# A change to a kernel

A Trainium2 kernel in Tile for eight cores. Each change is traced through the code before it is run; then its result is given, and at the end why.

## The inputs

From the reference program:

~~~python
D_MODEL = 2048
BATCH = 1
SEQ = 256
DEPTH = 1
FOX_HEADS = 8
FOX_HEAD_DIM = 128
FOX_WIDTH = FOX_HEADS * FOX_HEAD_DIM
NSA_HEADS = 8
NSA_KV_GROUPS = 2
NSA_HPG = NSA_HEADS // NSA_KV_GROUPS
NSA_QK_DIM = 192
NSA_V_DIM = 128
NSA_WIDTH = NSA_HEADS * NSA_V_DIM
CMP_BLOCK = 32
CMP_STRIDE = 16
CMP_HIDDEN = 256
SEL_BLOCK = 64
SEL_TOPK = 16
SEL_LOCAL = 2
FORCE_SCORE = 1.0e4
WINDOW = 512
Q_BLOCK = 128
SEL_Q_CHUNK = 32
KV_K = NSA_KV_GROUPS * NSA_QK_DIM
KV_V = NSA_KV_GROUPS * NSA_V_DIM
D_FF = -(-(8 * D_MODEL) // (3 * 256)) * 256
RMS_EPS = 1e-6
IN_SPLITS = (FOX_WIDTH, FOX_WIDTH, FOX_WIDTH, FOX_HEADS,
             NSA_HEADS * NSA_QK_DIM, KV_K, KV_V, KV_K, KV_V, KV_K, KV_V,
             3 * NSA_HEADS, D_MODEL, D_MODEL)
D_IN = sum(IN_SPLITS)
kernel_name = "hybrid_fox_nsa_gated_parallel_block"
~~~

The reference program's inputs, by name, type and shape, before any split over the cores:

~~~text
x: bfloat16 [1, 256, 2048]
norm_attn: bfloat16 [1, 2048]
w_in: bfloat16 [1, 2048, 10656]
fox_f_bias: bfloat16 [1, 8]
fox_q_gain: bfloat16 [1, 128]
fox_k_gain: bfloat16 [1, 128]
nsa_q_gain: bfloat16 [1, 192]
nsa_kc_gain: bfloat16 [1, 192]
nsa_ks_gain: bfloat16 [1, 192]
nsa_kw_gain: bfloat16 [1, 192]
cmp_pe_k: bfloat16 [1, 32, 192]
cmp_w1_k: bfloat16 [1, 6144, 256]
cmp_w2_k: bfloat16 [1, 256, 192]
cmp_pe_v: bfloat16 [1, 32, 128]
cmp_w1_v: bfloat16 [1, 4096, 256]
cmp_w2_v: bfloat16 [1, 256, 128]
w_up_fox: bfloat16 [1, 1024, 2048]
w_up_nsa: bfloat16 [1, 1024, 2048]
w_out: bfloat16 [1, 2048, 2048]
norm_ffn: bfloat16 [1, 2048]
w_ffn_gate: bfloat16 [1, 2048, 5632]
w_ffn_up: bfloat16 [1, 2048, 5632]
w_ffn_down: bfloat16 [1, 5632, 2048]
~~~

## The kernel

This version passes the check below. Parts that the changes do not touch are left out, as marked.

~~~python
import ml_dtypes
import numpy as np
from concourse import bass, mybir
BF = mybir.dt.bfloat16
F32 = mybir.dt.float32
F16 = mybir.dt.float16
ALU = mybir.AluOpType
ACT = mybir.ActivationFunctionType
AX = mybir.AxisListType
GROUPS = [list(range(8))]
ALL = ("core_a", "core_b", "hbm")
NEG = -1.0e30
EPS = 1e-6
C_ID, C_U, C_FM, C_N0, C_N1, C_CB, C_W = 0, 128, 384, 512, 640, 896, 928
def input_shard_spec():
    return {
        "cmp_w1_k": (None, ALL, None),
        "cmp_w1_v": (None, ALL, None),
        "cmp_pe_k": (None, ALL, None),
        "cmp_pe_v": (None, ALL, None),
        "w_up_fox": (None, None, ALL),
        "w_up_nsa": (None, None, ALL),
# ... lines 23 to 28 left out
def _constants():
# ... lines 30 to 38 left out
    for h in range(8):
# ... lines 40 to 43 left out
        for t in range(2):
# ... lines 45 to 47 left out
            c[h, :, C_CB + t * 16 + 15] = NEG * 1.0e-5
    return c.astype(ml_dtypes.bfloat16)
def kernel(tc, ins, outs):
    nc = tc.nc
    V, S, G, PE = nc.vector, nc.scalar, nc.gpsimd, nc.tensor
    pid_sp, pid_s, pid_g = nc.sync.partition_id(), S.partition_id(), G.partition_id()
    const_d = nc.inline_tensor(_constants(), name="blk_consts")
    w_in = ins["w_in"][0].rearrange("(k p) c -> p k c", p=128)
# ... lines 56 to 58 left out
    SYNC = mybir.DependencyInfo(mybir.DependencyClass.Sync, mybir.DependencyReason.DATA)
    def load(dst, src, depth=3, after=None):
        i = nc.sync.dma_start(out=dst, in_=src)
        if len(loads) >= depth:
            tc.add_manual_dep(i.ins, loads[-depth].ins.name, SYNC, reason="load pacing")
        if after is not None:
            tc.add_manual_dep(i.ins, after.ins.name, SYNC, reason="exchange first")
        loads.append(i)
        return i
    with (
        tc.sbuf_pool(name="wts", bufs=1) as wp,
        tc.sbuf_pool(name="sb", bufs=1) as sb,
        tc.sbuf_pool(name="tmp", bufs=2) as tp,
        tc.psum_pool(name="pt", bufs=2) as pt,
        tc.psum_pool(name="pm", bufs=6) as pm,
        tc.manual_schedule(),
    ):
        rx1 = sb.tile([128, 12288], BF, name="rx1")
        kvall = sb.tile([128, 2, 8, 243], F16, name="kvall")
        parts = rx1[:, 4096:6144].bitcast(F32).rearrange("p (r c) -> p r c", r=8)
        oall = rx1[:, 8192:12288].rearrange("p (t r m q) -> p t r m q", t=2, r=8, m=2)
        hall = rx1[:, :].rearrange("p (i r t) -> p i r t", i=6, r=8)
        rx2 = sb.tile([128, 4096], BF, name="rx2")
        mall = rx2[:, :].rearrange("p (t r m q) -> p t r m q", t=2, r=8, m=2)
        yall = rx2[:, :].rearrange("p (t r c) -> p t r c", t=2, r=8)
        xall = sb.tile([128, 2, 8, 2, 128], BF, name="xall")
        ssall = sb.tile([8, 256], F32, name="ssall")
        ar = [wp.tile([128, n], BF, name=f"ar{i}") for i, n in enumerate([8192, 8192, 8192])]
# ... lines 87 to 89 left out
        w_q0 = wp.tile([128, 8, 256], BF, name="w_vm")
# ... lines 91 to 93 left out
        w1v = ar[2][:, 4096:5120].rearrange("p (j c) -> p j c", j=4)
        w2k = ar[2][:, 5120:5504].rearrange("p (m c) -> p m c", m=2)
        w2v = ar[2][:, 5504:5760].rearrange("p (m c) -> p m c", m=2)
        sg_t = sb.tile([128, 1040], F32, name="sg")
        sg = sg_t[:, 0:1024].rearrange("p (m c t) -> p m c t", m=2, c=2)
        fxs = sg_t[:].bitcast(F16).rearrange("p (r q) -> p r q", r=8)
        fxr = rx1[:, 0:2080].bitcast(F16).rearrange("p (r q) -> p r q", r=8)
        wd_t = [wp.tile([128, 8, 256], BF, name=f"wd{i}") for i in range(6)]
        w_up = wd_t[4:6]
        idt = sb.tile([128, 128], BF, name="idt")
        S.dma_start(out=idt[:], in_=const_d[0, :, C_ID:C_ID + 128])
        graw = sb.tile([16, 128], BF, name="graw")
        S.dma_start(out=graw[:], in_=ins["norm_attn"][0].rearrange("(k p) -> k p", p=128))
# ... lines 107 to 109 left out
        for h in range(2):
            load(w_kv[:, 8 * h:8 * h + 8, :], w_in[:, 8 * h:8 * h + 8, bass.ds(4616 + pid_sp * 243, 256)])
        cst = sb.tile([128, C_W], BF, name="cst")
        S.dma_start(out=cst[:], in_=const_d[bass.ds(pid_s, 1), :, :].rearrange("o p c -> (o p) c"))
        grow = sb.tile([24, 128], BF, name="grow")
        G.memset(grow[:], 0.0)
        for nme, r0 in [("fox_q_gain", 0), ("fox_k_gain", 1)]:
            G.dma_start(out=grow[r0:r0 + 1, :], in_=ins[nme][:, :])
        perow = sb.tile([16, 128], BF, name="perow")
        G.memset(perow[:], 0.0)
        G.dma_start(out=perow[0:8, 0:96], in_=ins["cmp_pe_k"][0].rearrange("j (h d) -> (j h) d", h=2))
        G.dma_start(out=perow[8:12, :], in_=ins["cmp_pe_v"][0])
        for n, nme in enumerate(["nsa_q_gain", "nsa_kc_gain", "nsa_ks_gain", "nsa_kw_gain"]):
            G.dma_start(out=grow[2 + 2 * n:4 + 2 * n, 0:96], in_=ins[nme][0].rearrange("(h d) -> h d", h=2))
        G.dma_start(out=grow[10:12, :], in_=ins["norm_ffn"][0].rearrange("(h d) -> h d", h=2))
        fb = sb.tile([128, 8], BF, name="fb")
        G.dma_start(out=fb[:], in_=ins["fox_f_bias"][0].partition_broadcast(128))
        def load_wg(m, after=None):
            for h in range(2):
                load(wd_t[2 * m + h][:], w_in[:, 8 * h:8 * h + 8, bass.ds(6560 + m * 2048 + pid_sp * 256, 256)], after=after if h == 0 else None)
        for h in range(2):
            load(w_f[:, 8 * h:8 * h + 8, :], w_in[:, 8 * h:8 * h + 8, bass.ds(pid_sp * 384, 392)])
        load(w_q[0], w_in[:, 0:8, bass.ds(3080 + pid_sp * 192, 256)])
        ident = idt[:]
        G.memset(fxs, 0.0)
        ones_b = cst[:, C_U + 128:C_U + 256]
        warm = sb.tile([128, 512], BF, name="warm")
        V.memset(warm[:], 0.0)
        ones_f = sb.tile([128, 128], F32, name="ones_f")
        V.memset(ones_f[:], 1.0)
        epsT = sb.tile([128, 1], F32, name="epsT")
        V.memset(epsT[:], EPS)
        id16 = sb.tile([128, 128], F16, name="id16")
        V.tensor_copy(id16[:], ident)
        def rsqrt(out, ssq, n):
            l = tp.tile(list(out.shape), F32, name="rs_l")
            S.activation(l[:], ssq, ACT.Ln, scale=1.0 / n, bias=epsT[0:out.shape[0], :])
            S.activation(out, l[:], ACT.Exp, scale=-0.5)
        wps = pm.tile([128, 512], F32, name="mps")
        def keep_warm(n):
            for _ in range(n):
                PE.matmul(wps[:], warm[:, 0:128], warm[:], start=True, stop=True)
        keep_warm(14)
        r = sb.tile([128, 2], F32, name="r")
        gT = sb.tile([128, 16], F32, name="gT")
        xh = wp.tile([128, 2, 2048], F16, name="w_o")
        xT = sb.tile([128, 16, 256], F16, name="xT")
        xjunk = xT[:, 0:4, :].rearrange("p k t -> p (k t)")
        sa = [sb.tile([128, 1], F32, name=f"sa{t}") for t in range(2)]
        sv = [sb.tile([128, 1], F32, name=f"sv{t}") for t in range(2)]
# ... lines 160 to 170 left out
        pid_v = V.partition_id()
        gps = pt.tile([128, 16], BF, name="tps")
        PE.transpose(gps[:], graw[:], ident[0:16, 0:16])
        V.tensor_copy(gT[:], gps[:])
        psk = [pm.tile([128, 512], F32, name="mps") for _ in range(2)]
        xps = [(pm if kk < 3 else pt).tile([128, 4, 256], F16, name="mps" if kk < 3 else "tps") for kk in range(4)]
# ... lines 177 to 194 left out
        ) as cc:
            sems = list(cc.sems)
            def bcast(dst, src, pattern, acquire, **kw):
                s = sems.pop(0)
                kw = kw or {"repeat": pattern}
                inc = cc.remote_dma_broadcast_einops(dst, src, remote_sem=s, **kw)
                cc.wait_inc(s, inc, acquire=acquire)
            kv_sb = sb.tile([128, 2, 243], F16, name="kv_sb")
# ... lines 203 to 213 left out
            def gate_part(m, c, hf):
                if c == 0 and hf == 0:
                    gate_ps[m] = pm.tile([128, 2, 256], F32, name="mps")
                for k in range(8 * hf, 8 * hf + 8):
                    PE.matmul(gate_ps[m][:, c, :], wd_t[2 * m + k // 8][:, k % 8, c * 128:(c + 1) * 128], xT[:, k, :], start=k == 0, stop=k == 15)
            def gate_finish(m):
                zz = tp.tile([128, 2, 256], F32, name="f2", bufs=3)
                S.activation(zz[:], gate_ps[m][:], ACT.Exp, scale=-1.0)
                S.activation(zz[:], zz[:], ACT.Ln, bias=1.0)
                S.activation(sg[:, m, :, :], zz[:], ACT.Exp, scale=-1.0)
            xo = sb.tile([128, 2, 256], BF, name="xo")
            G.tensor_copy(xo[:], x_sb[:, :, bass.ds(pid_g * 256, 256)])
            id_f = sb.tile([128, 128], F32, name="id_f")
            G.tensor_copy(id_f[:], ident)
            gc_ps = pt.tile([128, 24], BF, name="tps")
            PE.transpose(gc_ps[:], grow[:], ident[0:24, 0:24])
            gc = sb.tile([128, 24], F32, name="gc")
            V.tensor_copy(gc[:], gc_ps[:])
            pe_ps = pt.tile([128, 16], BF, name="tps")
            PE.transpose(pe_ps[:], perow[:], ident[0:16, 0:16])
            peT = sb.tile([128, 16], F32, name="peT")
            V.tensor_copy(peT[:], pe_ps[:])
            gfox = sb.tile([128, 1], F32, name="gfox")
            V.scalar_tensor_tensor(gfox[:], gc[:, 0:1], 128.0 ** -0.5, gc[:, 1:2], ALU.mult, ALU.mult)
            gns = sb.tile([96, 3, 2], F32, name="gns")
            for n in range(3):
                V.scalar_tensor_tensor(gns[:, n, :], gc[0:96, 2:4], 192.0 ** -0.5, gc[0:96, 4 + 2 * n:6 + 2 * n], ALU.mult, ALU.mult)
            blk_k = sb.tile([96, 2, 4, 32], F16, name="blk_k")
            blk_v = sb.tile([128, 4, 32], F16, name="blk_v")
            G.memset(blk_k[:], 0.0)
            G.memset(blk_v[:], 0.0)
            fps = [pm.tile([128, 392], F32, name="mps") for _ in range(2)]
            def fox_proj(t, ks):
                for k in ks:
                    PE.matmul(fps[t][:], xT[:, k, t * 128:(t + 1) * 128], w_f[:, k, :], start=k == 0, stop=k == 15)
            def fox_evict(t, copy, p):
                copy(fxs[:, :, 256 + t], fps[t][:, 384:392])
                for j in range(3):
                    slot = fxs[:, bass.ds((p * 3 + j) % 8, 1), t * 128:(t + 1) * 128].rearrange("p o q -> p (o q)")
                    copy(slot, fps[t][:, j * 128:(j + 1) * 128])
                V.tensor_tensor(fxs[:, :, 258 + t], fps[t][:, 384:392], fxs[:, :, 256 + t], ALU.subtract)
            fox_proj(0, range(16))
            fox_proj(1, range(8))
            def windows(src, p):
                v = src[:, :, bass.ds(p * 4, 228)]
                return [v[:, :, j:j + 225:16] for j in range(4)]
            for h in range(2):
                ps = pt.tile([128, 2, 256], F16, name="tps")
                for g in range(2):
                    for t in range(2):
                        PE.transpose(ps[0:96, g, t * 128:(t + 1) * 128], kvf[:, t, g * 192 + h * 96:g * 192 + h * 96 + 96], id16[:])
                for j, wv in enumerate(windows(ps[0:96], pid_s if h else pid_v)):
                    dst = blk_k[:, h, j, :].rearrange("p (g i) -> p g i", g=2)[:, :, 0:15]
                    if h:
                        S.activation(dst, wv, ACT.Identity, bias=peT[0:96, 2 * j + h:2 * j + h + 1])
                    else:
                        V.tensor_scalar(dst, wv, peT[0:96, 2 * j + h:2 * j + h + 1], None, ALU.add)
            ps = pm.tile([128, 2, 256], F16, name="mps")
            for g in range(2):
                for t in range(2):
                    PE.transpose(ps[:, g, t * 128:(t + 1) * 128], kvf[:, t, 384 + g * 128:512 + g * 128], id16[:])
            for j, wv in enumerate(windows(ps, pid_v)):
                V.tensor_scalar(blk_v[:, j, :].rearrange("p (g i) -> p g i", g=2)[:, :, 0:15], wv, peT[:, 8 + j:9 + j], None, ALU.add)
            fox_proj(1, range(8, 16))
            fox_evict(0, S.copy, pid_s)
            kn = sb.tile([128, 2, 2, 192], F16, name="kn")
            ks_ss = sb.tile([128, 2, 2], F32, name="ks_ss")
            rk = sb.tile([128, 2, 2], F32, name="rk")
            vv = [kvf[:, :, bass.ds(1024 + 640 * n + (pid_g // 4) * 128, 128)] for n in range(2)]
            kk_s, kk_v = ([kvf[:, :, bass.ds(640 + 640 * n + (p // 4) * 192, 192)] for n in range(2)] for p in (pid_s, pid_v))
            for n in range(2):
                for t in range(2):
                    jk = tp.tile([128, 192], BF, name="jk")
                    S.activation(jk[:], kk_s[n][:, t, :], ACT.Square, accum_out=ks_ss[:, n, t:t + 1])
            rsqrt(rk[:], ks_ss[:], 192)
            eg = sb.tile([128, 2, 3], F32, name="eg")
            S.activation(eg[:], kvf[:, :, bass.ds(pid_s * 3 + 1920, 3)], ACT.Exp, scale=-1.0)
            fox_evict(1, V.tensor_copy, pid_v)
            bcast(fxr, fxs, None, [fxr], rearrange="R p S q -> S p R q")
            for n in range(2):
                for t in range(2):
                    V.tensor_scalar(kn[:, n, t, :], kk_v[n][:, t, :], rk[:, n, t:t + 1], None, ALU.mult)
            V.tensor_scalar(eg[:], eg[:], 1.0, None, ALU.add)
            V.reciprocal(eg[:], eg[:])
            part_sb = sb.tile([128, 4, 32], F32, name="part_sb")
            psc = pm.tile([128, 4, 32], F32, name="mps")
            for m in range(2):
                for n in range(8):
                    PE.matmul(psc[:, m, :], w1k[:, n % 2, n // 2, m:256:2], blk_k[:, n % 2, n // 2, :], start=n == 0, stop=n == 7)
            for m in range(2):
                for n in range(4):
                    PE.matmul(psc[:, 2 + m, :], w1v[:, n, m:256:2], blk_v[:, n, :], start=n == 0, stop=n == 3)
            i_part = V.tensor_copy(part_sb[:], psc[:])
            bcast(parts, part_sb[:].rearrange("p m i -> p (m i)"), "R p c -> S p R c", [parts])
            load_wg(0, after=i_part)
            load_wg(1)
            for m, nme in enumerate(["w_up_fox", "w_up_nsa"]):
                load(w_up[m][:], ins[nme][0].rearrange("(k p) c -> p k c", p=128))
            def fx(p, n):
                return fxr[:, bass.ds((p + 8 * n) // 3, 1), 0:256].rearrange("p o (t q) -> p (o t) q", t=2)
            vn = sb.tile([128, 2, 2, 128], F16, name="vn")
            for n in range(2):
                G.tensor_copy(vn[:, n, :, :], vv[n])
            fv = sb.tile([128, 2, 128], F16, name="fv")
            G.tensor_copy(fv[:], fx(pid_g, 2))
            qps = [pm.tile([128, 192], F32, name="mps") for _ in range(2)]
            def q_proj(t):
                for k in range(16):
                    PE.matmul(qps[t][:], xT[:, k, t * 128:(t + 1) * 128], w_q[k // 8][:, k % 8, 0:192], start=k == 0, stop=k == 15)
            q_proj(0)
            fss = sb.tile([128, 2, 2], F32, name="fss")
            frs = sb.tile([128, 2, 2], F32, name="frs")
            for n in range(2):
                for t in range(2):
                    jk = tp.tile([128, 192], BF, name="jk")
                    S.activation(jk[:, 0:128], fx(pid_s, n)[:, t, :], ACT.Square, accum_out=fss[:, n, t:t + 1])
            rsqrt(frs[:], fss[:], 128)
            z = sb.tile([128, 2], F32, name="z")
            V.tensor_tensor(z[:], fxr[:, 7, 256:258], fxr[:, 7, 258:260], ALU.add)
            V.tensor_tensor(z[:], z[:], fb[:, bass.ds(pid_v, 1)].to_broadcast([128, 2]), ALU.add)
            az = sb.tile([128, 2], F32, name="az")
            S.activation(az[:], z[:], ACT.Abs)
            S.activation(az[:], az[:], ACT.Exp, scale=-1.0)
            S.activation(az[:], az[:], ACT.Ln, bias=1.0)
            V.tensor_scalar(z[:], z[:], -1.0, 0.0, ALU.mult, ALU.max)
            V.tensor_tensor(z[:], z[:], az[:], ALU.add)
            zh = sb.tile([128, 2, 2], F32, name="zh")
            zhb = sb.tile([128, 2], BF, name="zhb")
            V.tensor_copy(zhb[:], z[:])
            V.tensor_copy(zh[:, 0, :], zhb[:])
            V.tensor_tensor(zh[:, 1, :], z[:], zh[:, 0, :], ALU.subtract)
            L = sb.tile([128, 2, 2, 128], BF, name="L")
            for n in range(2):
                for t in range(2):
                    (V if t == 0 else G).tensor_scalar(L[:, n, t, :], ones_b, zh[:, n, t:t + 1], None, ALU.mult)
            qss = sb.tile([128, 2], F32, name="qss")
            rq = sb.tile([128, 2], F32, name="rq")
            jk = tp.tile([128, 192], BF, name="jk")
            S.activation(jk[:], qps[0][:], ACT.Square, accum_out=qss[:, 0:1])
            q_proj(1)
            hp = sb.tile([128, 4, 15], F32, name="hp")
            pv = parts.rearrange("p r (m g i) -> p m g i r", m=4, g=2)
            V.tensor_reduce(hp[:], pv[:, :, bass.ds(pid_v // 4, 1), 0:15, :].rearrange("p m o i r -> p (m o) i r"), AX.X, ALU.add)
            eh = sb.tile([128, 4, 15], F32, name="eh")
            S.activation(eh[:], hp[:], ACT.Exp, scale=-1.0)
            S.activation(eh[:], eh[:], ACT.Ln, bias=1.0)
            S.activation(eh[:], eh[:], ACT.Exp, scale=-1.0)
            hs = sb.tile([128, 4, 15], BF, name="hs")
            jk = tp.tile([128, 192], BF, name="jk")
            S.activation(jk[:], qps[1][:], ACT.Square, accum_out=qss[:, 1:2])
            rsqrt(rq[:], qss[:], 192)
            fn = sb.tile([128, 2, 2, 128], F16, name="fn")
            for n in range(2):
                for t in range(2):
                    V.tensor_scalar(fn[:, n, t, :], fx(pid_v, n)[:, t, :], frs[:, n, t:t + 1], None, ALU.mult)
            V.tensor_tensor(hs[:], eh[:], hp[:], ALU.mult)
            qn = sb.tile([128, 2, 192], F16, name="qn")
            S.activation(qn[:, 0, :], qps[0][:], ACT.Copy, scale=rq[:, 0:1])
            V.tensor_scalar(qn[:, 1, :], qps[1][:], rq[:, 1:2], None, ALU.mult)
            fqT = sb.tile([128, 256], F16, name="fqT")
            fkT = sb.tile([128, 256], F16, name="fkT")
            fT = []
            for n in range(2):
                ps = pm.tile([128, 256], F16, name="mps")
                fT.append(ps)
                for t in range(2):
                    PE.transpose(ps[:, t * 128:(t + 1) * 128], fn[:, n, t, :], id16[:])
            S.copy(fqT[:], fT[0][:])
            V.tensor_scalar(fkT[:], fT[1][:], gfox[:], None, ALU.mult)
            knT = sb.tile([96, 2, 2, 256], F16, name="knT")
            knp = []
            for n in range(2):
                ps = pt.tile([128, 2, 256], F16, name="tps")
                knp.append(ps)
                for h in range(2):
                    for t in range(2):
                        PE.transpose(ps[0:96, h, t * 128:(t + 1) * 128], kn[:, n, t, h * 96:(h + 1) * 96], id16[:])
            for h in range(2):
                S.activation(knT[:, 1, h, :], knp[1][0:96, h, :], ACT.Copy, scale=gns[:, 2, h:h + 1])
                V.tensor_scalar(knT[:, 0, h, :], knp[0][0:96, h, :], gns[:, 1, h:h + 1], None, ALU.mult)
            nqT = sb.tile([96, 2, 256], F16, name="nqT")
# ... lines 395 to 397 left out
            def load_gu(g, hf, **kw):
                ks = slice(8 * hf, 8 * hf + 8)
                load(w_gu[:, ks, g, :], wv[g][:, ks, 0:256], **kw)
            def load_guB(g, q4, **kw):
                ks = slice(4 * q4, 4 * q4 + 4)
                load(w_guB[g][:, ks, :], wv[g][:, ks, 256:704], **kw)
            oT = sb.tile([128, 2, 2, 128], BF, name="oT")
            def fox_scores(t):
                w = 128 * (t + 1)
                ps = pm.tile([128, 512], F32, name="mps")
                PE.matmul(ps[:, 0:w], fqT[:, t * 128:(t + 1) * 128], fkT[:, 0:w], start=True, stop=False)
                PE.matmul(ps[:, t * 128:w], ident, cst[:, C_FM:C_FM + 128], start=False, stop=False)
                for n in range(2):
                    PE.matmul(ps[:, 0:w], L[:, n, 0, :], cst[:, C_U:C_U + w], start=False, stop=(t == 0 and n == 1))
                    if t == 1:
                        PE.matmul(ps[:, 128:256], L[:, n, 1, :], cst[:, C_U:C_U + 128], start=False, stop=n == 1)
                return ps[:, 0:w].rearrange("p (n w) -> p n w", n=1)
            def nsa_scores(t):
                w = 128 * (t + 1)
                ps = pm.tile([128, 2, 256], F32, name="mps")
                for n in range(2):
                    for h in range(2):
                        PE.matmul(ps[:, n, 0:w], nqT[:, h, t * 128:(t + 1) * 128], knT[:, n, h, 0:w], start=h == 0, stop=False)
                    PE.matmul(ps[:, n, 0:w], ident, cst[:, (C_N0 if t == 0 else C_N1):(C_N0 if t == 0 else C_N1) + w], start=False, stop=True)
                return ps[:, :, 0:w]
            def cmp_scores():
                ps = pm.tile([128, 2, 16], F32, name="mps")
                for t in range(2):
                    for h in range(2):
                        PE.matmul(ps[:, t, :], nqT[:, h, t * 128:(t + 1) * 128], kcT[:, h, :], start=h == 0, stop=False)
                    PE.matmul(ps[:, t, :], ident, cst[:, C_CB + 16 * t:C_CB + 16 * t + 16], start=False, stop=True)
                return ps[:]
            def sm_max(ps):
                nm = tp.tile([128, ps.shape[1]], F32, name="nm", bufs=5)
                V.tensor_reduce(nm[:], ps, AX.X, ALU.max, negate=True)
                return ps, nm
            def sm_exp(st):
                ps, nm = st
                N, w = ps.shape[1:]
                p = tp.tile([128, N, w], BF, name=f"p{N}{w}", bufs=1)
                sm = tp.tile([128, N], F32, name="sm", bufs=5)
                for n in range(N):
                    S.activation(p[:, n, :], ps[:, n, :], ACT.Exp, bias=nm[:, n:n + 1], accum_out=sm[:, n:n + 1])
                return p, sm
            def sm_norm(st, gate=None):
                p, sm = st
                V.reciprocal(sm[:], sm[:])
                for n in range(p.shape[1]):
                    if gate is None:
                        V.tensor_scalar(p[:, n, :], p[:, n, :], sm[:, n:n + 1], None, ALU.mult)
                    else:
                        V.tensor_scalar(p[:, n, :], p[:, n, :], sm[:, n:n + 1], gate[:, n:n + 1], ALU.mult, ALU.mult)
            def transposed(st, copy):
                p = st[0]
                N, w = p.shape[1:]
                nb, kk = (w + 127) // 128, min(w, 128)
                ps = pt.tile([128, N, nb, 128], BF, name="tps")
                for n in range(N):
                    for b in range(nb):
                        PE.transpose(ps[0:kk, n, b, :], p[:, n, b * 128:b * 128 + kk], ident)
                pT = tp.tile([128, N, nb, 128], BF, name=f"pT{N}{w}", bufs=1)
                copy(pT[0:kk], ps[0:kk])
                return pT
            i_o = []
            for g, hf in [(0, 0), (0, 1), (1, 0)]:
                load_gu(g, hf)
            def out_T(t, fT, nT, cT):
                po = pm.tile([128, 2, 128], F32, name="mps")
                for b in range(t + 1):
                    PE.matmul(po[:, 0, :], fv[:, b, :], fT[:, 0, b, :], start=b == 0, stop=b == t)
                for n in range(2):
                    for b in range(t + 1):
                        PE.matmul(po[:, 1, :], vn[:, n, b, :], nT[:, n, b, :], start=n + b == 0, stop=False)
                PE.matmul(po[:, 1, :], vc[:], cT[0:15, t, 0, :], start=False, stop=True)
                i_o.append(S.copy(oT[:, t], po[:]))
                bcast(oall[:, t], oT[:, t], "R p m q -> S p R m q", [oall[:, t]])
            pkc = pm.tile([128, 512], F32, name="mps")
            for m in range(2):
                PE.matmul(pkc[0:15, 0:192], hs[:, m, :], w2k[:, m, :], start=m == 0, stop=m == 1)
            for m in range(2):
                PE.matmul(pkc[0:15, 256:384], hs[:, 2 + m, :], w2v[:, m, :], start=m == 0, stop=m == 1)
            kss = sb.tile([15, 1], F32, name="kss")
            krs = sb.tile([15, 1], F32, name="krs")
            jk = tp.tile([128, 192], BF, name="jk")
            S.activation(jk[0:15, :], pkc[0:15, 0:192], ACT.Square, accum_out=kss[:])
            rsqrt(krs[:], kss[:], 192)
            f0 = fox_scores(0)
            f1 = fox_scores(1)
            qp = pm.tile([96, 2, 256], F16, name="mps")
            for t in range(2):
                for h in range(2):
                    PE.transpose(qp[:, h, t * 128:(t + 1) * 128], qn[:, t, h * 96:(h + 1) * 96], id16[:])
            V.tensor_copy(nqT[:], qp[:])
            kcn = sb.tile([15, 192], F16, name="kcn")
            V.tensor_scalar(kcn[:], pkc[0:15, 0:192], krs[:], None, ALU.mult)
            f0 = sm_max(f0)
            n0 = nsa_scores(0)
            ps = pt.tile([96, 2, 16], F16, name="tps")
            for h in range(2):
                PE.transpose(ps[:, h, 0:15], kcn[:, h * 96:(h + 1) * 96], id16[0:15, 0:15])
            kcT = sb.tile([96, 2, 16], F16, name="kcT")
            G.memset(kcT[:], 0.0)
            for h in range(2):
                V.tensor_scalar(kcT[:, h, 0:15], ps[:, h, 0:15], gns[:, 0, h:h + 1], None, ALU.mult)
            f0 = sm_exp(f0)
            f1 = sm_exp(sm_max(f1))
            n1 = nsa_scores(1)
            n0 = sm_exp(sm_max(n0))
            vc = sb.tile([15, 128], F16, name="vc")
            S.copy(vc[:], pkc[0:15, 256:384])
            cc_ = cmp_scores()
            cc_ = sm_exp(sm_max(cc_))
            n1 = sm_exp(sm_max(n1))
            gate_part(0, 0, 0)
            sm_norm(f0)
            sm_norm(f1)
            Tf0 = transposed(f0, V.tensor_copy)
            Tf1 = transposed(f1, S.copy)
            sm_norm(n0, eg[:, 0, 1:3])
            gate_part(0, 0, 1)
            Tn0 = transposed(n0, V.tensor_copy)
            sm_norm(cc_, eg[:, :, 0:1].rearrange("p t o -> p (t o)"))
            sm_norm(n1, eg[:, 1, 1:3])
            gate_part(0, 1, 0)
            Tc = transposed(cc_, V.tensor_copy)
            Tn1 = transposed(n1, S.copy)
            out_T(0, Tf0, Tn0, Tc)
            gate_part(0, 1, 1)
# ... lines 526 to 529 left out
            def gate_tok(ps, t):
                for k in range(16):
                    PE.matmul(ps, wd_t[2 + k // 8][:, k % 8, 128:256], xT[:, k, t * 128:(t + 1) * 128], start=k == 0, stop=k == 15)
            def sigmoid(out, z, tmp):
                S.activation(tmp, z, ACT.Exp, scale=-1.0)
                S.activation(tmp, tmp, ACT.Ln, bias=1.0)
                S.activation(out, tmp, ACT.Exp, scale=-1.0)
            gate_tok(gate_ps[1][:, 1, 0:128], 0)
            zz = tp.tile([128, 512], F32, name="f2", bufs=3)
            sgf = sg.rearrange("p m c t -> p (m c t)")
            sigmoid(sgf[:, 512:896], gate_ps[1][:].rearrange("p c t -> p (c t)")[:, 0:384], zz[:, 0:384])
            w_o = wp.tile([128, 16, 256], BF, name="w_o")
# ... lines 542 to 544 left out
            mg = sb.tile([128, 2, 2, 128], BF, name="mg")
            i_mg = [None]
            def merge(t):
                tok = slice(t * 128, (t + 1) * 128)
                pr = tp.tile([128, 2, 2, 128], F32, name="pr")
                def up(ps, m, c):
                    for R in range(8):
                        PE.matmul(ps, w_up[m][:, R, c * 128:(c + 1) * 128], oall[:, t, R, m, :], start=R == 0, stop=R == 7)
                ps = pm.tile([128, 2, 128], F32, name="mps")
# ... lines 554 to 556 left out
                for c in range(2):
                    ps = pm.tile([128, 128], F32, name="mps")
# ... lines 559 to 562 left out
            x1T = sb.tile([128, 2, 256], F32, name="x1T")
            x1g = sb.tile([128, 2, 2, 128], BF, name="x1g")
            sq = tp.tile([128, 2, 256], BF, name="sqb")
            ss1 = sb.tile([1, 256], F32, name="ss1")
            i_x1 = [None]
            def w_out(t):
                tok = slice(t * 128, (t + 1) * 128)
                pss = []
                for c in range(2):
                    ps = pm.tile([128, 128], F32, name="mps")
# ... lines 573 to 581 left out
            glt = pm.tile([128, 128], F32, name="mps")
# ... lines 583 to 586 left out
            xoT = sb.tile([128, 2, 256], BF, name="xoT")
            ps = pt.tile([128, 2, 256], BF, name="tps")
# ... lines 589 to 592 left out
            xoG = tp.tile([128, 2, 256], F32, name="f2", bufs=3)
# ... lines 594 to 600 left out
            w5 = wp.tile([128, 16, 2, 64], BF, name="w_vm")
# ... lines 602 to 606 left out
            def ffn_mm(out, i, g, t=None):
                for k in range(16):
                    rhs = xall[:, :, k // 2, k % 2, :] if t is None else xall[:, t, k // 2, k % 2, :]
                    if i < 2:
                        w = w_gu[:, k, g, i * 128:i * 128 + 128]
                    elif i < 5:
                        w = w_guB[g][:, k, (i - 2) * 128:(i - 1) * 128]
                    else:
                        w = w5[:, k, :, :].rearrange("p g c -> p (g c)")
                    PE.matmul(out, w, rhs, start=k == 0, stop=k == 15)
            x1o = sb.tile([128, 2, 256], F32, name="x1o")
            def own_rows(t):
                ps = pm.tile([128, 256], F32, name="mps")
                for c in range(2):
                    PE.transpose(ps[:, c * 128:(c + 1) * 128], x1T[:, c, t * 128:(t + 1) * 128], id_f[:])
                S.copy(x1o[:, t, :], ps[:])
            def sum_squares():
                ps1 = pm.tile([1, 512], F32, name="mps")
                for c in range(2):
                    PE.matmul(ps1[:, 0:256], ones_b[:, 0:1], sq[:, c, :], start=c == 0, stop=c == 1)
                V.tensor_copy(ss1[:], ps1[:, 0:256])
                bcast(ssall[:], ss1[:], "R p t -> S (R p) t", [ssall[:]])
            own_rows(0)
            r2B = sb.tile([128, 1, 256], F32, name="r2B")
            def ffn_tail(i, ps):
                n = 128 if i < 5 else 64
                gu = tp.tile([128, 2, 256], F32, name="f2", bufs=3)
# ... lines 634 to 638 left out
                th = tp.tile([128, 256], F32, name="th")
                S.activation(th[0:n, :], gu[0:n, 0, :], ACT.Tanh, scale=0.5)
                V.scalar_tensor_tensor(th[0:n, :], th[0:n, :], 1.0, gu[0:n, 0, :], ALU.add, ALU.mult)
                hT = tp.tile([128, 256], BF, name="hT", bufs=3)
# ... lines 643 to 647 left out
            for i in range(6):
                ps = pm.tile([128, 2, 256], F32, name="mps")
# ... lines 650 to 656 left out
                elif i < 5:
                    ffn_mm(ps[:, 0, :], i, 0)
                    if i == 1:
                        r2_ps = pm.tile([128, 512], F32, name="mps")
# ... lines 661 to 671 left out
            y = sb.tile([128, 2, 256], BF, name="y")
            for t, c0, n_c in [(0, 0, 256), (1, 0, 128), (1, 128, 128)]:
                cs, tok = slice(c0, c0 + n_c), slice(t * 128, (t + 1) * 128)
                ps = pm.tile([128, 512], F32, name="mps")
# ... lines 676 to 685 left out
~~~

## The check

Each version is built for the chip and then run in the instruction-level simulator with its race detector on. The run must end, and the outputs must be finite and agree with the reference within bounds. A version can fail by a data race, a semaphore race, a deadlock, NaN or inf, wrong values, a read of memory that it has not written, or a refusal by the build. The simulator fills memory that was never written with NaN and refuses most reads of bytes that still belong to an earlier tile. Tile gives a tile its slot at its first write; tiles of one tag take their slots in the order in which the code first writes them, while other ready work may be reordered; a deadlock over slots is found when the kernel is built.

## Change 1, to the kernel above

~~~diff
--- before.py
+++ after.py
@@ -75,7 +75,7 @@
     ):
         rx1 = sb.tile([128, 12288], BF, name="rx1")
         kvall = sb.tile([128, 2, 8, 243], F16, name="kvall")
-        parts = rx1[:, 4096:6144].bitcast(F32).rearrange("p (r c) -> p r c", r=8)
+        parts = rx1[:, 4096:5120].rearrange("p (r c) -> p r c", r=8)
         oall = rx1[:, 8192:12288].rearrange("p (t r m q) -> p t r m q", t=2, r=8, m=2)
         hall = rx1[:, :].rearrange("p (i r t) -> p i r t", i=6, r=8)
         rx2 = sb.tile([128, 4096], BF, name="rx2")
@@ -97,7 +97,9 @@
         sg_t = sb.tile([128, 1040], F32, name="sg")
         sg = sg_t[:, 0:1024].rearrange("p (m c t) -> p m c t", m=2, c=2)
         fxs = sg_t[:].bitcast(F16).rearrange("p (r q) -> p r q", r=8)
+        fxs_z = sg_t[:].rearrange("p (r q) -> p r q", r=8)[:, :, 128:130]
         fxr = rx1[:, 0:2080].bitcast(F16).rearrange("p (r q) -> p r q", r=8)
+        fxr_z = rx1[:, 0:2080].bitcast(F32).rearrange("p (r q) -> p r q", r=8)[:, :, 128:130]
         wd_t = [wp.tile([128, 8, 256], BF, name=f"wd{i}") for i in range(6)]
         w_up = wd_t[4:6]
         idt = sb.tile([128, 128], BF, name="idt")
@@ -247,13 +249,26 @@
                 for k in ks:
                     PE.matmul(fps[t][:], xT[:, k, t * 128:(t + 1) * 128], w_f[:, k, :], start=k == 0, stop=k == 15)
             def fox_evict(t, copy, p):
-                copy(fxs[:, :, 256 + t], fps[t][:, 384:392])
+                copy(fxs_z[:, :, t], fps[t][:, 384:392])
                 for j in range(3):
                     slot = fxs[:, bass.ds((p * 3 + j) % 8, 1), t * 128:(t + 1) * 128].rearrange("p o q -> p (o q)")
-                    copy(slot, fps[t][:, j * 128:(j + 1) * 128])
-                V.tensor_tensor(fxs[:, :, 258 + t], fps[t][:, 384:392], fxs[:, :, 256 + t], ALU.subtract)
+                    i = copy(slot, fps[t][:, j * 128:(j + 1) * 128])
+                return i
             fox_proj(0, range(16))
             fox_proj(1, range(8))
+            kn = sb.tile([128, 2, 2, 192], F16, name="kn")
+            ks_ss = sb.tile([128, 2, 2], F32, name="ks_ss")
+            rk = sb.tile([128, 2, 2], F32, name="rk")
+            vv = [kvf[:, :, bass.ds(1024 + 640 * n + (pid_g // 4) * 128, 128)] for n in range(2)]
+            kk_s, kk_v = ([kvf[:, :, bass.ds(640 + 640 * n + (p // 4) * 192, 192)] for n in range(2)] for p in (pid_s, pid_v))
+            for n in range(2):
+                for t in range(2):
+                    jk = tp.tile([128, 192], BF, name="jk")
+                    S.activation(jk[:], kk_s[n][:, t, :], ACT.Square, accum_out=ks_ss[:, n, t:t + 1])
+            rsqrt(rk[:], ks_ss[:], 192)
+            vn = sb.tile([128, 2, 2, 128], F16, name="vn")
+            for n in range(2):
+                G.tensor_copy(vn[:, n, :, :], vv[n])
             def windows(src, p):
                 v = src[:, :, bass.ds(p * 4, 228)]
                 return [v[:, :, j:j + 225:16] for j in range(4)]
@@ -274,28 +289,13 @@
                     PE.transpose(ps[:, g, t * 128:(t + 1) * 128], kvf[:, t, 384 + g * 128:512 + g * 128], id16[:])
             for j, wv in enumerate(windows(ps, pid_v)):
                 V.tensor_scalar(blk_v[:, j, :].rearrange("p (g i) -> p g i", g=2)[:, :, 0:15], wv, peT[:, 8 + j:9 + j], None, ALU.add)
+            for n in range(2):
+                for t in range(2):
+                    V.tensor_scalar(kn[:, n, t, :], kk_v[n][:, t, :], rk[:, n, t:t + 1], None, ALU.mult)
             fox_proj(1, range(8, 16))
             fox_evict(0, S.copy, pid_s)
-            kn = sb.tile([128, 2, 2, 192], F16, name="kn")
-            ks_ss = sb.tile([128, 2, 2], F32, name="ks_ss")
-            rk = sb.tile([128, 2, 2], F32, name="rk")
-            vv = [kvf[:, :, bass.ds(1024 + 640 * n + (pid_g // 4) * 128, 128)] for n in range(2)]
-            kk_s, kk_v = ([kvf[:, :, bass.ds(640 + 640 * n + (p // 4) * 192, 192)] for n in range(2)] for p in (pid_s, pid_v))
-            for n in range(2):
-                for t in range(2):
-                    jk = tp.tile([128, 192], BF, name="jk")
-                    S.activation(jk[:], kk_s[n][:, t, :], ACT.Square, accum_out=ks_ss[:, n, t:t + 1])
-            rsqrt(rk[:], ks_ss[:], 192)
-            eg = sb.tile([128, 2, 3], F32, name="eg")
-            S.activation(eg[:], kvf[:, :, bass.ds(pid_s * 3 + 1920, 3)], ACT.Exp, scale=-1.0)
-            fox_evict(1, V.tensor_copy, pid_v)
-            bcast(fxr, fxs, None, [fxr], rearrange="R p S q -> S p R q")
-            for n in range(2):
-                for t in range(2):
-                    V.tensor_scalar(kn[:, n, t, :], kk_v[n][:, t, :], rk[:, n, t:t + 1], None, ALU.mult)
-            V.tensor_scalar(eg[:], eg[:], 1.0, None, ALU.add)
-            V.reciprocal(eg[:], eg[:])
-            part_sb = sb.tile([128, 4, 32], F32, name="part_sb")
+            i_fx = fox_evict(1, V.tensor_copy, pid_v)
+            part_sb = sb.tile([128, 4, 32], BF, name="part_sb")
             psc = pm.tile([128, 4, 32], F32, name="mps")
             for m in range(2):
                 for n in range(8):
@@ -303,54 +303,40 @@
             for m in range(2):
                 for n in range(4):
                     PE.matmul(psc[:, 2 + m, :], w1v[:, n, m:256:2], blk_v[:, n, :], start=n == 0, stop=n == 3)
-            i_part = V.tensor_copy(part_sb[:], psc[:])
+            S.copy(part_sb[:], psc[:])
             bcast(parts, part_sb[:].rearrange("p m i -> p (m i)"), "R p c -> S p R c", [parts])
-            load_wg(0, after=i_part)
+            fxs_u = sg_t[:].bitcast(mybir.dt.uint16).rearrange("p (r q) -> p r q", r=8)
+            fxr_u = rx1[:, 0:2080].bitcast(mybir.dt.uint16).rearrange("p (r q) -> p r q", r=8)
+            bcast(fxr_u, fxs_u, None, [fxr_u], rearrange="R p S q -> S p R q")
+            load_wg(0, after=i_fx)
             load_wg(1)
             for m, nme in enumerate(["w_up_fox", "w_up_nsa"]):
                 load(w_up[m][:], ins[nme][0].rearrange("(k p) c -> p k c", p=128))
             def fx(p, n):
                 return fxr[:, bass.ds((p + 8 * n) // 3, 1), 0:256].rearrange("p o (t q) -> p (o t) q", t=2)
-            vn = sb.tile([128, 2, 2, 128], F16, name="vn")
-            for n in range(2):
-                G.tensor_copy(vn[:, n, :, :], vv[n])
-            fv = sb.tile([128, 2, 128], F16, name="fv")
-            G.tensor_copy(fv[:], fx(pid_g, 2))
+            knT = sb.tile([96, 2, 2, 256], F16, name="knT")
+            for n in range(2):
+                ps = pt.tile([128, 2, 256], F16, name="tps")
+                for h in range(2):
+                    for t in range(2):
+                        PE.transpose(ps[0:96, h, t * 128:(t + 1) * 128], kn[:, n, t, h * 96:(h + 1) * 96], id16[:])
+                for h in range(2):
+                    if n:
+                        S.activation(knT[:, 1, h, :], ps[0:96, h, :], ACT.Copy, scale=gns[:, 2, h:h + 1])
+                    else:
+                        V.tensor_scalar(knT[:, 0, h, :], ps[0:96, h, :], gns[:, 1, h:h + 1], None, ALU.mult)
             qps = [pm.tile([128, 192], F32, name="mps") for _ in range(2)]
-            def q_proj(t):
+            qss = sb.tile([128, 2], F32, name="qss")
+            rq = sb.tile([128, 2], F32, name="rq")
+            eg = sb.tile([128, 2, 3], F32, name="eg")
+            S.activation(eg[:], kvf[:, :, bass.ds(pid_s * 3 + 1920, 3)], ACT.Exp, scale=-1.0)
+            V.tensor_scalar(eg[:], eg[:], 1.0, None, ALU.add)
+            V.reciprocal(eg[:], eg[:])
+            for t in range(2):
                 for k in range(16):
                     PE.matmul(qps[t][:], xT[:, k, t * 128:(t + 1) * 128], w_q[k // 8][:, k % 8, 0:192], start=k == 0, stop=k == 15)
-            q_proj(0)
-            fss = sb.tile([128, 2, 2], F32, name="fss")
-            frs = sb.tile([128, 2, 2], F32, name="frs")
-            for n in range(2):
-                for t in range(2):
-                    jk = tp.tile([128, 192], BF, name="jk")
-                    S.activation(jk[:, 0:128], fx(pid_s, n)[:, t, :], ACT.Square, accum_out=fss[:, n, t:t + 1])
-            rsqrt(frs[:], fss[:], 128)
-            z = sb.tile([128, 2], F32, name="z")
-            V.tensor_tensor(z[:], fxr[:, 7, 256:258], fxr[:, 7, 258:260], ALU.add)
-            V.tensor_tensor(z[:], z[:], fb[:, bass.ds(pid_v, 1)].to_broadcast([128, 2]), ALU.add)
-            az = sb.tile([128, 2], F32, name="az")
-            S.activation(az[:], z[:], ACT.Abs)
-            S.activation(az[:], az[:], ACT.Exp, scale=-1.0)
-            S.activation(az[:], az[:], ACT.Ln, bias=1.0)
-            V.tensor_scalar(z[:], z[:], -1.0, 0.0, ALU.mult, ALU.max)
-            V.tensor_tensor(z[:], z[:], az[:], ALU.add)
-            zh = sb.tile([128, 2, 2], F32, name="zh")
-            zhb = sb.tile([128, 2], BF, name="zhb")
-            V.tensor_copy(zhb[:], z[:])
-            V.tensor_copy(zh[:, 0, :], zhb[:])
-            V.tensor_tensor(zh[:, 1, :], z[:], zh[:, 0, :], ALU.subtract)
-            L = sb.tile([128, 2, 2, 128], BF, name="L")
-            for n in range(2):
-                for t in range(2):
-                    (V if t == 0 else G).tensor_scalar(L[:, n, t, :], ones_b, zh[:, n, t:t + 1], None, ALU.mult)
-            qss = sb.tile([128, 2], F32, name="qss")
-            rq = sb.tile([128, 2], F32, name="rq")
             jk = tp.tile([128, 192], BF, name="jk")
             S.activation(jk[:], qps[0][:], ACT.Square, accum_out=qss[:, 0:1])
-            q_proj(1)
             hp = sb.tile([128, 4, 15], F32, name="hp")
             pv = parts.rearrange("p r (m g i) -> p m g i r", m=4, g=2)
             V.tensor_reduce(hp[:], pv[:, :, bass.ds(pid_v // 4, 1), 0:15, :].rearrange("p m o i r -> p (m o) i r"), AX.X, ALU.add)
@@ -358,40 +344,66 @@
             S.activation(eh[:], hp[:], ACT.Exp, scale=-1.0)
             S.activation(eh[:], eh[:], ACT.Ln, bias=1.0)
             S.activation(eh[:], eh[:], ACT.Exp, scale=-1.0)
-            hs = sb.tile([128, 4, 15], BF, name="hs")
             jk = tp.tile([128, 192], BF, name="jk")
             S.activation(jk[:], qps[1][:], ACT.Square, accum_out=qss[:, 1:2])
             rsqrt(rq[:], qss[:], 192)
-            fn = sb.tile([128, 2, 2, 128], F16, name="fn")
-            for n in range(2):
-                for t in range(2):
-                    V.tensor_scalar(fn[:, n, t, :], fx(pid_v, n)[:, t, :], frs[:, n, t:t + 1], None, ALU.mult)
+            hs = sb.tile([128, 4, 15], BF, name="hs")
             V.tensor_tensor(hs[:], eh[:], hp[:], ALU.mult)
+            pkc = pm.tile([128, 512], F32, name="mps")
+            for m in range(2):
+                PE.matmul(pkc[0:15, 0:192], hs[:, m, :], w2k[:, m, :], start=m == 0, stop=m == 1)
+            for m in range(2):
+                PE.matmul(pkc[0:15, 256:384], hs[:, 2 + m, :], w2v[:, m, :], start=m == 0, stop=m == 1)
+            z = sb.tile([128, 2], F32, name="z")
+            V.tensor_tensor(z[:], fxr_z[:, 7, :], fb[:, bass.ds(pid_v, 1)].to_broadcast([128, 2]), ALU.add)
+            fss = sb.tile([128, 2, 2], F32, name="fss")
+            frs = sb.tile([128, 2, 2], F32, name="frs")
+            for n in range(2):
+                for t in range(2):
+                    jf = tp.tile([128, 128], BF, name="jf")
+                    V.tensor_tensor_reduce(jf[:], fx(pid_v, n)[:, t, :], fx(pid_v, n)[:, t, :], 1.0, 0.0, ALU.mult, ALU.add, fss[:, n, t:t + 1])
+            az = sb.tile([128, 2], F32, name="az")
+            S.activation(az[:], z[:], ACT.Abs)
+            S.activation(az[:], az[:], ACT.Exp, scale=-1.0)
+            S.activation(az[:], az[:], ACT.Ln, bias=1.0)
+            V.tensor_scalar(z[:], z[:], -1.0, 0.0, ALU.mult, ALU.max)
             qn = sb.tile([128, 2, 192], F16, name="qn")
             S.activation(qn[:, 0, :], qps[0][:], ACT.Copy, scale=rq[:, 0:1])
             V.tensor_scalar(qn[:, 1, :], qps[1][:], rq[:, 1:2], None, ALU.mult)
+            V.tensor_tensor(z[:], z[:], az[:], ALU.add)
+            rsqrt(frs[:], fss[:], 128)
+            kss = sb.tile([15, 1], F32, name="kss")
+            krs = sb.tile([15, 1], F32, name="krs")
+            jk = tp.tile([128, 192], BF, name="jk")
+            S.activation(jk[0:15, :], pkc[0:15, 0:192], ACT.Square, accum_out=kss[:])
+            rsqrt(krs[:], kss[:], 192)
+            zh = sb.tile([128, 2, 2], F32, name="zh")
+            zhb = sb.tile([128, 2], BF, name="zhb")
+            V.tensor_copy(zhb[:], z[:])
+            nqT = sb.tile([96, 2, 256], F16, name="nqT")
+            qp = pm.tile([96, 2, 256], F16, name="mps")
+            for t in range(2):
+                for h in range(2):
+                    PE.transpose(qp[:, h, t * 128:(t + 1) * 128], qn[:, t, h * 96:(h + 1) * 96], id16[:])
+            V.tensor_copy(zh[:, 0, :], zhb[:])
+            V.tensor_copy(nqT[:], qp[:])
+            V.tensor_tensor(zh[:, 1, :], z[:], zh[:, 0, :], ALU.subtract)
+            fn = sb.tile([128, 2, 2, 128], F16, name="fn")
+            for n in range(2):
+                for t in range(2):
+                    V.tensor_scalar(fn[:, n, t, :], fx(pid_v, n)[:, t, :], frs[:, n, t:t + 1], None, ALU.mult)
+            kcn = sb.tile([15, 192], F16, name="kcn")
+            V.tensor_scalar(kcn[:], pkc[0:15, 0:192], krs[:], None, ALU.mult)
+            kcT = sb.tile([96, 2, 16], F16, name="kcT")
+            G.memset(kcT[:], 0.0)
+            fv = sb.tile([128, 2, 128], F16, name="fv")
+            G.tensor_copy(fv[:], fx(pid_g, 2))
+            L = sb.tile([128, 2, 2, 128], BF, name="L")
+            for n in range(2):
+                for t in range(2):
+                    V.tensor_scalar(L[:, n, t, :], ones_b, zh[:, n, t:t + 1], None, ALU.mult)
             fqT = sb.tile([128, 256], F16, name="fqT")
             fkT = sb.tile([128, 256], F16, name="fkT")
-            fT = []
-            for n in range(2):
-                ps = pm.tile([128, 256], F16, name="mps")
-                fT.append(ps)
-                for t in range(2):
-                    PE.transpose(ps[:, t * 128:(t + 1) * 128], fn[:, n, t, :], id16[:])
-            S.copy(fqT[:], fT[0][:])
-            V.tensor_scalar(fkT[:], fT[1][:], gfox[:], None, ALU.mult)
-            knT = sb.tile([96, 2, 2, 256], F16, name="knT")
-            knp = []
-            for n in range(2):
-                ps = pt.tile([128, 2, 256], F16, name="tps")
-                knp.append(ps)
-                for h in range(2):
-                    for t in range(2):
-                        PE.transpose(ps[0:96, h, t * 128:(t + 1) * 128], kn[:, n, t, h * 96:(h + 1) * 96], id16[:])
-            for h in range(2):
-                S.activation(knT[:, 1, h, :], knp[1][0:96, h, :], ACT.Copy, scale=gns[:, 2, h:h + 1])
-                V.tensor_scalar(knT[:, 0, h, :], knp[0][0:96, h, :], gns[:, 1, h:h + 1], None, ALU.mult)
-            nqT = sb.tile([96, 2, 256], F16, name="nqT")
             wv = [ins[n][0].rearrange("(k p) c -> p k c", p=128) for n in ("w_ffn_gate", "w_ffn_up")]
             w_gu = ar[0][:].rearrange("p (k g c) -> p k g c", k=16, g=2)
             w_guB = [ar[1 + g][:, 0:7168].rearrange("p (k c) -> p k c", k=16) for g in range(2)]
@@ -471,43 +483,31 @@
                 PE.matmul(po[:, 1, :], vc[:], cT[0:15, t, 0, :], start=False, stop=True)
                 i_o.append(S.copy(oT[:, t], po[:]))
                 bcast(oall[:, t], oT[:, t], "R p m q -> S p R m q", [oall[:, t]])
-            pkc = pm.tile([128, 512], F32, name="mps")
-            for m in range(2):
-                PE.matmul(pkc[0:15, 0:192], hs[:, m, :], w2k[:, m, :], start=m == 0, stop=m == 1)
-            for m in range(2):
-                PE.matmul(pkc[0:15, 256:384], hs[:, 2 + m, :], w2v[:, m, :], start=m == 0, stop=m == 1)
-            kss = sb.tile([15, 1], F32, name="kss")
-            krs = sb.tile([15, 1], F32, name="krs")
-            jk = tp.tile([128, 192], BF, name="jk")
-            S.activation(jk[0:15, :], pkc[0:15, 0:192], ACT.Square, accum_out=kss[:])
-            rsqrt(krs[:], kss[:], 192)
-            f0 = fox_scores(0)
-            f1 = fox_scores(1)
-            qp = pm.tile([96, 2, 256], F16, name="mps")
-            for t in range(2):
-                for h in range(2):
-                    PE.transpose(qp[:, h, t * 128:(t + 1) * 128], qn[:, t, h * 96:(h + 1) * 96], id16[:])
-            V.tensor_copy(nqT[:], qp[:])
-            kcn = sb.tile([15, 192], F16, name="kcn")
-            V.tensor_scalar(kcn[:], pkc[0:15, 0:192], krs[:], None, ALU.mult)
-            f0 = sm_max(f0)
             n0 = nsa_scores(0)
+            n1 = nsa_scores(1)
+            fT = []
+            for n in range(2):
+                ps = pm.tile([128, 256], F16, name="mps")
+                fT.append(ps)
+                for t in range(2):
+                    PE.transpose(ps[:, t * 128:(t + 1) * 128], fn[:, n, t, :], id16[:])
+            S.copy(fqT[:], fT[0][:])
+            V.tensor_scalar(fkT[:], fT[1][:], gfox[:], None, ALU.mult)
             ps = pt.tile([96, 2, 16], F16, name="tps")
             for h in range(2):
                 PE.transpose(ps[:, h, 0:15], kcn[:, h * 96:(h + 1) * 96], id16[0:15, 0:15])
-            kcT = sb.tile([96, 2, 16], F16, name="kcT")
-            G.memset(kcT[:], 0.0)
             for h in range(2):
                 V.tensor_scalar(kcT[:, h, 0:15], ps[:, h, 0:15], gns[:, 0, h:h + 1], None, ALU.mult)
-            f0 = sm_exp(f0)
+            n0 = sm_exp(sm_max(n0))
+            f0 = fox_scores(0)
+            f1 = fox_scores(1)
+            cc_ = cmp_scores()
+            f0 = sm_exp(sm_max(f0))
             f1 = sm_exp(sm_max(f1))
-            n1 = nsa_scores(1)
-            n0 = sm_exp(sm_max(n0))
+            cc_ = sm_exp(sm_max(cc_))
+            n1 = sm_exp(sm_max(n1))
             vc = sb.tile([15, 128], F16, name="vc")
             S.copy(vc[:], pkc[0:15, 256:384])
-            cc_ = cmp_scores()
-            cc_ = sm_exp(sm_max(cc_))
-            n1 = sm_exp(sm_max(n1))
             gate_part(0, 0, 0)
             sm_norm(f0)
             sm_norm(f1)
~~~

### Trace

1. The diff, in order.
   - `parts`: 1024 BF elements of `rx1` (4096:5120) instead of 2048 viewed as F32.
   - `fxs_z`, `fxr_z`: F32 views of the gate-logit columns of `sg_t` and `rx1`.
   - `fox_evict`: writes one F32 logit instead of an F16 pair, and returns its last copy.
   - `kn`, `ks_ss`, `rk`, `vn` move up; `eg` moves down.
   - `part_sb` becomes BF and is copied by `S`; the `parts` broadcast now precedes the `fxr` one, which goes through uint16 views; `load_wg(0)` waits on `i_fx`.
   - `knT` moves before the q projection, with `pt` tiles used one at a time.
   - `pkc`, `qp`, `nqT`, `kcn` and the `kcT` memset move up; `fss` uses `V.tensor_tensor_reduce` with new tag `jf`; `L` is all on `V`.
   - `n0` and `n1` scores precede the `fT` transposes, then `f0`, `f1`, `cc_`; the `vc` copy comes last.

2. Do the F32 views cover the right bytes? `sg_t` has 1040 F32 = 8 × 130. F32 columns 128:130 are bytes 512 to 519 of each 520-byte row, thus F16 columns 256:260. Q, K and V slots use F16 columns 0:256, so nothing overlaps. On receipt, `rx1[:, 0:2080]` is 4160 bytes, again 8 × 520, and `fxr_z[:, 7, :]` is row 7, columns 128:130. The old sum of high and low halves becomes one F32 value, [128, 2], which matches `z`.

3. Who writes `fxr_z` before `z` reads it? `bcast(fxr_u, fxs_u, ...)` moves 8 rows of 260 uint16, which is every byte, and acquires `fxr_u`, the same bytes of the same tile `rx1`. `G.memset(fxs, 0.0)` covers all of `sg_t`, so slots a core does not fill carry zeros. The uint16 type also keeps half of an F32 from being treated as an F16 NaN in transit. Written, and under a tracked tile.

4. Is the BF `parts` consistent? `part_sb` is [128, 4 × 32], `parts` is r=8, c=128, and `pv` splits 128 as m=4, g=2, i=16. The span 4096:5120 clears `fxr` (ends 2080) and `oall` (starts 8192). Each partial is rounded once to bf16 before an F32 reduction into `hp`; `hs` is bf16 already. The relative rounding is about 2^-9 per partial, comparable with roundings already on that path. The exact tolerance is not printed, but a visible break in value is not.

5. Could a peer's later exchange overwrite `parts` or `fxr` before they are read? `hall` covers all of `rx1`. Its values need a peer's FFN, which needs every core's `oall`. A core sends `oT` only after `out_T`, which consumes `vc` (from `hp`), `fv`, and scores derived from `fn` and `z`. All reads of both regions feed that send, so the exchange chain closes this.

6. Does swapping the broadcasts pair the wrong semaphore? `sems.pop(0)` is called in the same order on all cores: the next one for `parts`, the one after for `fxr`. Each wait uses its own `s` and `inc`. The number of calls is unchanged.

7. `load_wg(0, after=i_fx)`: `i` in `fox_evict` is the last of three `V.tensor_copy` results, assigned in every loop. That instruction depends on `fps[1]`, hence `w_f` and `xT`, loaded earlier. No dependence on `wd_t` runs back to it.

8. Moved names. `kn` needs `kvf` and `pid_v`, both earlier (`blk_k` already transposes `kvf` here); `rk` is written before the V multiplies. `knT` reads `gns` and `kn`, both written. `kcT` gets its memset before the closure `cmp_scores` runs; column 15 stays zero. `vc` is assigned before `out_T(0, ...)`. `eg` is computed before `sm_norm(n0, eg...)`. `q_proj` has no printed later caller.

9. Do the engines wait in a circle? On V: `z`, four `fss`, `max` on `z`, `qn[:,1]`, `z+az`, `zhb`, `nqT`, `fn`, `kcn`, `L`. On S: Abs, Exp, Ln, `qn[:,0]`, `rsqrt(frs)`, the square of `pkc`, `krs`. V's `max` waits for Abs; Abs needs only the first `z`. `rsqrt(frs)` needs `fss`, earlier on V. `nqT` needs `qp`, which needs both `qn` halves, earlier on each queue. `fn` needs `frs`, `kcn` needs `krs`, and neither S instruction needs anything later on V. PE: `pkc` needs `hs` from the parts, then `qp`, `n0`, `n1`. No cycle appears.

10. Do the six `mps` slots suffice? Order of first writes: `psc`, `qps0`, `qps1`, `pkc`, `qp`, `n0`, `n1`, `fT0`, `fT1`, `f0`, `f1`, `cc_`, gate. At `fT1`, live are `pkc`, `n0`, `n1`, `fT0`, `fT1`: five (`nqT` released `qp`). `f0` needs `fqT` and `fkT`, so both `fT` tiles are finished. At `f1`: `pkc`, `n0`, `n1`, `f0`, `f1`, five at most. `cc_` is the sixth, and `n0`'s Exp precedes it. The gate tile comes after all five exps and `vc`.

11. Would a fixed ring of slots change that? Counting `psc` as 0, `f0` would take the slot of `pkc`, whose last read, `S.copy(vc[:], ...)`, follows `f0`'s Exp on S; that would deadlock. Tile, however, allocates from a free pool, not by a fixed index, and at `f0` three slots are free in code order. Even if left-out lines keep `wps` live, `cc_` can take the slot of finished `n0`. The suspicion closes on the free pool.

12. `pt` and other tags: `knT`'s two `ps` are evicted in turn, then `kcT`'s tile, then `transposed`; two buffers suffice. `nm` and `sm` hold five softmaxes for bufs=5. The `p` names are 2128, 1128, 1256, 216, 2256, all distinct.

13. PSUM rules: `pkc` runs its second `start` after the first group stopped; the Trainium skill says the flag clears bits, not data, so columns 0:192 survive. S and V reads of `pkc` share a bank, and Tile serializes same-bank pairs within a tensor.

14. Is `tensor_tensor_reduce` legal? Both inputs are the same SBUF view at partition 0, so the quadrants agree; `jf` is a BF discard and the accumulator `fss` is F32. The Trainium skill does not say how the builder checks this call. Its argument order (out, two inputs, scale, scalar, two ops, accumulator) is self-consistent. `jf` adds 512 bytes per partition and `part_sb` shrinks by 256.

15. Weighing: no printed line yields a race, an unwritten read or a cycle. The riskiest new access is `fxr_z[:, 7, :]`, closed by the uint16 broadcast that covers and acquires the same bytes. Remaining doubts are slot pressure around `pkc` and the builder's treatment of the new reduce. The forecast is a pass.

Verdict before the run: it passes the check (chance of passing: 72 in 100).

### Result

The version passed the check.

## Why change 1 passed

A near version produced NaN or inf:

~~~text
concourse.bass_interp.WorkerFailure: Worker process crashed during simulation: 1 (exit code 1), 2 (exit code 1), 3 (exit code 1), 4 (exit code 1), 5 (exit code 1), 6 (exit code 1), 7 (exit code 1), 8 (exit code 1)
Worker 1 raised bass_rust.NonfiniteError: sg_126 has 10 nan elements, 0.030048076923076924%
(The other workers' errors are in this exception's `raised`, and on stderr.)
~~~

From that version to this one:

~~~diff
--- before.py
+++ after.py
@@ -306,5 +306,7 @@
             S.copy(part_sb[:], psc[:])
             bcast(parts, part_sb[:].rearrange("p m i -> p (m i)"), "R p c -> S p R c", [parts])
-            bcast(fxr, fxs, None, [fxr], rearrange="R p S q -> S p R q")
+            fxs_u = sg_t[:].bitcast(mybir.dt.uint16).rearrange("p (r q) -> p r q", r=8)
+            fxr_u = rx1[:, 0:2080].bitcast(mybir.dt.uint16).rearrange("p (r q) -> p r q", r=8)
+            bcast(fxr_u, fxs_u, None, [fxr_u], rearrange="R p S q -> S p R q")
             load_wg(0, after=i_fx)
             load_wg(1)
~~~

The change could most easily have broken where one 520-byte row of `sg_t` carries two types: F16 values in columns 0:256 and, through `fxs_z`, two F32 logits in F16 columns 256:260. The exchange has to move those bytes without interpreting them.

`bcast(fxr_u, fxs_u, None, [fxr_u], rearrange="R p S q -> S p R q")` does so: both sides are uint16, 8 rows of 260 columns, and `fxr_u` names the same bytes of `rx1` that `fx` and `fxr_z` read.

The near version sent `fxs`, the F16 view. Its run stopped with `sg_126 has 10 nan elements, 0.030048076923076924%`. That percentage makes 33280 elements, which is 128 × 260: likely one sent row block read as F16. The low half of an F32 logit can have all five F16 exponent bits set, and then reads as NaN unless its ten fraction bits are all zero. The high half would need a logit of at least 2^121. A uint16 has no such pattern. The rule, that a view sent in a float type by a broadcast like this one is tested for finite values, comes from the message. The bytes sent are the same in both versions.

On a chip. No chip run of this version is shown, and a pass in the simulator leaves that open.

The trace in hindsight. The forecast was right. Step 3 decided it: "The uint16 type also keeps half of an F32 from being treated as an F16 NaN in transit", which is the near version's failure.

Step 10 holds as an upper bound: "`cc_` is the sixth" counts `n0` as live, and the code has `n0 = sm_exp(sm_max(n0))` before `fox_scores(0)`, so in code order `cc_` is the fifth. Step 11 miscounts for that reason: "at `f0` three slots are free in code order" should be four, since of the tiles that step 10 lists only `pkc` and `n1` are then live; the conclusion stands.

Step 4 left the tolerance open and step 14 the reduce's legality; the pass settles both for the simulator. Step 11 rested on a free pool of slots.

To carry over. When one buffer carries fields of two float types, check the type in which each transfer reads the whole of it: an integer view of the same width moves the bytes without a NaN test on half of a wider value.
